# A change to a kernel

A Trainium2 kernel in raw Bass. Each change is traced through the code before it is run; then its result is given, and at the end why.

## The inputs

From the reference program:

~~~python
D_MODEL = 1024
BATCH = 1
SEQ = 512
DEPTH = 2
DEC_BATCH = 8
DEC_SEQ = 1
PAST_LEN = 2048
PAGE_SIZE = 128
N_A_LAYERS = DEPTH // 2
N_B_LAYERS = DEPTH - N_A_LAYERS
HEAD_DIM = 64
D_MEM = D_MODEL // 4
N_MEM_HEADS = D_MEM // HEAD_DIM
N_MEM_TOK = 256
D_RNN = D_MODEL - D_MEM
N_LRU_BLOCKS = D_RNN // HEAD_DIM
LRU_BLOCK = D_RNN // N_LRU_BLOCKS
CONV_W = 4
LRU_C = 8.0
N_HEADS = D_RNN // HEAD_DIM
N_KV_GROUPS = 4
HEADS_PER_GROUP = N_HEADS // N_KV_GROUPS
CMP_LEN = 32
CMP_STRIDE = 16
CMP_HID = 2 * HEAD_DIM
SEL_LEN = 64
N_SEL = 16
WINDOW = 512
N_BUCKETS = 32
MAX_DISTANCE = 1024
N_GROUPS = 4
EXPERTS_PER_GROUP = 8
N_EXPERTS = N_GROUPS * EXPERTS_PER_GROUP
D_EXPERT = 128
TOP_K_IN_GROUP = 2
ALPHA = (2 * DEPTH) ** 0.25
BETA = (8 * DEPTH) ** -0.25
Q_BLOCK = 128
LN_EPS = 1e-5
NEG = -1e30
FORCE = 1e9
SCALE = HEAD_DIM ** -0.5
D_IN_A = 2 * D_RNN + D_MEM
D_IN_B = N_HEADS * HEAD_DIM + 3 * N_HEADS + D_MEM
D_KV_SHARED = 3 * 2 * N_KV_GROUPS * HEAD_DIM
~~~

The reference program's inputs, by name, type and shape:

~~~text
x_prompt: float32 [1, 512, 1024]
x_sample: float32 [8, 1, 1024]
mem_prompt: float32 [1, 256, 1024]
cache_cmp_kv: float32 [160, 128, 2, 4, 64]
cache_slc_kv: float32 [160, 128, 2, 4, 64]
cache_win_kv: float32 [8, 512, 2, 4, 64]
cache_mem_kv: float32 [2, 8, 256, 2, 4, 64]
state_lru_h: float32 [1, 8, 768]
state_conv: float32 [1, 8, 3, 768]
page_table: int32 [8, 16]
w_in_a: float32 [1, 1024, 1792]
conv_w: float32 [1, 4, 768]
conv_b: float32 [1, 768]
w_rg: float32 [1, 12, 64, 64]
b_rg: float32 [1, 768]
w_ig: float32 [1, 12, 64, 64]
b_ig: float32 [1, 768]
lru_lambda: float32 [1, 768]
w_in_b: float32 [1, 1024, 1060]
w_kv_shared: float32 [1024, 1536]
cmp_pe: float32 [2, 32, 64]
cmp_w1: float32 [2, 2048, 128]
cmp_b1: float32 [2, 128]
cmp_w2: float32 [2, 128, 64]
rel_bias: float32 [32, 12]
w_mem_kv: float32 [2, 1024, 512]
w_out: float32 [2, 1024, 1024]
ln1_g: float32 [2, 1024]
ln1_b: float32 [2, 1024]
ln2_g: float32 [2, 1024]
ln2_b: float32 [2, 1024]
w_router_g: float32 [2, 1024, 4]
b_router_g: float32 [2, 4]
w_router_e: float32 [2, 1024, 32]
b_router_e: float32 [2, 32]
w_exp_gate: float32 [2, 32, 1024, 128]
w_exp_up: float32 [2, 32, 1024, 128]
w_exp_down: float32 [2, 32, 128, 1024]
~~~

## The kernel

This version passes the check below. Parts that the changes do not touch are left out, as marked.

~~~python
import math
from contextlib import ExitStack
import numpy as np
import concourse.bass as bass
from concourse import mybir
F32 = mybir.dt.float32
I32 = mybir.dt.int32
ALU = mybir.AluOpType
ACT = mybir.ActivationFunctionType
AX = mybir.AxisListType
P = 128
D = 1024
KT = D // P
T = 512
B = 8
TOK = T + B
HALF = TOK // 2
QT = T // P
# ... lines 19 to 21 left out
GRP = 4
HPG = 3
NH = GRP * HPG
RNN = 6
PAGES = 16
NPOOL = 160
NC = 127
NCP = 31
PAST = 2048
# ... lines 31 to 33 left out
EGRP = 4
EPG = 8
# ... lines 36 to 40 left out
RING = 6
ROWS = B * NH
# ... lines 43 to 47 left out
C_INB = C_KV + 12
C_OUT1 = C_INB + 9
# ... lines 50 to 60 left out
NPK = _n
# ... lines 62 to 64 left out
def attention_jobs():
    jobs = [(0, qt, "mem", h) for qt in range(QT) for h in range(4)]
    for qt in range(QT):
        for h in range(NH):
            jobs += [(1, qt, br, h) for br in ("cmp", "slc", "win")]
        jobs += [(1, qt, "mem", h) for h in range(4)]
# ... lines 71 to 76 stand in the diff
    return bass.AP(tensor=ap.tensor, offset=ap.offset, ap=dims)
def dram_rows(ap, n):
    return bass.AP(tensor=ap.tensor, offset=ap.offset, ap=[[0, n]] + [list(x) for x in ap.ap][1:])
def build(nc, dr):
    ctx = ExitStack()
    with ctx:
        def sb(name, shape, dt=F32):
            return ctx.enter_context(nc.sbuf_tensor("sb_" + name, shape, dt))
        def sem(name):
            return ctx.enter_context(nc.semaphore(name))
        ring = sb("ring", [P, RING, D])
        X = sb("X", [P, KT, TOK])
        R = sb("R", [P, KT, TOK])
        MIX = sb("MIX", [P, KT, TOK])
        compK = sb("compK", [P, B, 2, P])
# ... lines 92 to 98 stand in the diff
        onesD = sb("onesD", [P, P])
        wr = sb("wr", [P, 2, KT, 36])
        rb = sb("rb", [P, 2, 36])
        tabx = sb("tabx", [33, NH])
        tab96 = sb("tab96", [32, ROWS])
        cover = sb("cover", [P, NSB])
        w2s = sb("w2s", [P, 2, 64])
        pages = sb("pages", [1, P], I32)
# ... lines 107 to 116 left out
        PS = ctx.enter_context(nc.psum_tensor("PS", [P, 8, 512], F32))
        def ar(off, *dims):
            n = int(np.prod(dims))
            assert off + n <= AR, (off, dims)
            v = arena[:, off:off + n]
            if len(dims) == 1:
                return v
            names = "abcde"[:len(dims)]
            pat = f"p ({' '.join(names)}) -> p {' '.join(names)}"
            return v.rearrange(pat, **{names[i]: dims[i] for i in range(1, len(dims))})
# ... lines 127 to 129 left out
        Rf = R[:, :, :].rearrange("p a b -> p (a b)")
        Mf = MIX[:, :, :].rearrange("p a b -> p (a b)")
        memT = Mf[:, 0:2048].rearrange("p (k t) -> p k t", k=KT)
# ... lines 133 to 158 left out
        kvb1 = ar(12976, 4096)
        L96 = ar(17072, PAST + 8)
# ... lines 161 to 167 stand in the diff
        vrow_parts = [(0, 0, B, Mf[0:1, 0:2048]), (1, 0, 6, Mf[0:1, 2048:3584]), (1, 6, B, Mf[0:1, 3640:4152])]
        def vrow(i, b, pair):
            for part, b0, b1, v in vrow_parts:
                if part == i and b0 <= b < b1:
                    a = (b - b0) * 256 + pair * P
                    return v[:, a:a + P]
        TH = ar(10800, NH, T)
# ... lines 175 to 177 left out
        mixTM = [ar(20016 + 1024 * i, D) for i in range(2)]
# ... lines 179 to 206 left out
        XT = [ar(5300 + D * i, KT, P) for i in range(2)]
        xg = [ar(7348 + D * i, D) for i in range(2)]
# ... lines 209 to 218 stand in the diff
        rd_stored = sem("rd_stored")
        memset_done = sem("memset_done")
        w_land = [sem(f"w_land{i}") for i in range(RING)]
        w_used = sem("w_used")
# ... lines 223 to 225 left out
        tab_moved = sem("tab_moved")
        cc_land = [sem("cc_land0"), sem("cc_land1")]
# ... lines 228 to 249 left out
        v_done = sem("v_done")
        o_done = sem("o_done")
# ... lines 252 to 257 stand in the diff
        dm_t, dm_pt, dm_out = sem("dm_turned"), sem("dm_moved"), sem("dm_out")
        dc_s, dc_max, dc_exp, dc_p = sem("dc_scores"), sem("dc_max"), sem("dc_exp"), sem("dc_probs")
        dc_t, dc_sum, dc_imp = sem("dc_turned"), sem("dc_headsum"), sem("dc_importance")
        ds_s, ds_max, ds_exp, ds_p = sem("ds_scores"), sem("ds_max"), sem("ds_exp"), sem("ds_probs")
        ds_t, ds_pt, ds_o, ds_out = sem("ds_turned"), sem("ds_moved"), sem("ds_values"), sem("ds_out")
# ... lines 263 to 304 left out
        th_in = sem("th_in")
# ... lines 306 to 308 left out
        def at_least(eng, s, v):
            if not (isinstance(v, int) and v <= 0):
                eng.wait_ge(s, v)
# ... lines 312 to 314 left out
        def lin_moved(eng, i):
            at_least(eng, lin_act, lin_engine[:max(i, 0)].count("act"))
            at_least(eng, lin_dve, lin_engine[:max(i, 0)].count("dve"))
# ... lines 318 to 320 left out
        tiles5 = [(i * P, P) for i in range(QT)] + [(T, B)]
        def halves(ap):
            return ap.rearrange("p (h t) -> p h t", h=2)
        FILLS = ([("mem", 0)] * 4 + [("mem", 1)] * 4 + [("slck", b) for b in range(B)] +
# ... lines 325 to 333 stand in the diff
        def job_nk(j):
            layer, qt, br, h = JOBS[j]
            return {"cmp": NCP, "mem": MEM}.get(br, (qt + 1) * P)
        def job_place(j):
            layer, qt, br, h = JOBS[j]
            qs = slice(qt * P, qt * P + P)
            if br == "mem":
                r0, pair = 64 * (h % 2), h // 2
                return (mq0, mq1)[layer][r0:r0 + 64, pair, qs], memK[r0:r0 + 64, layer, pair, :]
            g, hh = divmod(h, HPG)
            r0, pair = 64 * (g % 2), g // 2
# ... lines 345 to 348 left out
        def job_value(j, kt):
            layer, qt, br, h = JOBS[j]
# ... lines 351 to 356 left out
        def job_column(j):
            layer, qt, br, h = JOBS[j]
            if br == "mem":
                return (0 if layer == 0 else 768) + h * 64
            g, hh = divmod(h, HPG)
            return ((g // 2) * HPG + hh) * P + 64 * (g % 2)
# ... lines 363 to 368 stand in the diff
            return 3 * u + 4 - (2 if isinstance(b, int) and b * 16 + u == UNITS - 1 else 0)
        block = ctx.enter_context(nc.Block())
        @block.sync
        def _(sp):
            sp.dma_start(pages[:], dr["pages"]).then_inc(pages_in, 16)
            def slot_free(c):
                at_least(sp, w_used, c - RING + 1)
            def load_chunk(c):
                slot_free(c)
                row = c if c < C_MOE0 else c - 3 * (UNITS - EXPERTS)
                sp.dma_start(ring[:, c % RING, :], dr["wstream"][row]).then_inc(w_land[c % RING], 16)
            def fill_pages(buf, landed, pool, b):
                for j in range(PAGES):
                    pg = sp.value_load(pages[0:1, bass.ds(b * PAGES + j, 1)], min_val=0, max_val=NPOOL - 1)
                    sp.dma_start(buf[:, j], pool[bass.ds(pg, 1)].rearrange("o p j -> (o p) j")).then_inc(landed, 16)
            ccf = [v.rearrange("p a b c -> p a (b c)") for v in ccb]
# ... lines 385 to 394 stand in the diff
                    fill_pages(ccf[u], cc_land[u], dr["cc"], i * 2 + 2 + u)
            for c in range(C_INA, C_OUT0):
                load_chunk(c)
            def mem_fills(layer):
                for n, (kind, b0) in enumerate((("k", 0), ("k", 4), ("v", 0), ("v", 4))):
                    f = 4 * layer + n
                    at_least(sp, kv_used, f - 1)
                    sp.dma_start(mem_half[f % 2], dr["mem" + kind][layer, b0:b0 + 4].rearrange("b p x -> p b x")
                                 ).then_inc(kv_land[f % 2], 16)
            sp.wait_ge(gmm_done, 12)
# ... lines 405 to 407 left out
            def moe_loads(layer):
                c0 = C_MOE[layer]
                if layer == 0:
                    sp.wait_ge(lin_dve, KT)
                    sp.dma_start(w1h, dr["w1h"]).then_inc(w1h_in, 16)
                for rt in range(NRT):
                    sp.wait_ge(xs_moved, 2 * (NRT * layer + rt) + 2)
                    sp.dma_start(dr["x_tm"][rt * RT:rt * RT + RT], rows_tm[rt][0:RT]).then_inc(x_stored, 16)
                sp.wait_ge(slots_ready, 1 + layer)
# ... lines 417 to 419 left out
                def load(u, part, at, b):
                    c = c0 + (gate_place(u, b) + part if part < 2 else down_place(u, b))
                    sp.wait_ge(w_used, b * 48 + (c - RING + 1))
# ... lines 423 to 436 left out
                with sp.Fori(1, 3) as b:
# ... lines 438 to 440 left out
            for c in range(C_KV, C_OUT1):
                load_chunk(c)
# ... lines 443 to 462 stand in the diff
        @block.gpsimd
        def _(pool):
            pool.dma_start(dr["o_winold"], dr["winnat"][:, 1:, :]).then_inc(stores, 16)
            pool.wait_ge(tab_moved, 1)
            pool.dma_start(dr["rd"], rrow).then_inc(rd_stored, 16)
            pool.wait_ge(rd_stored, 16)
            pool.dma_start(dr["rd_rows"], dram_rows(dr["rd"].rearrange("(o h) m -> o (h m)", o=1), P)
# ... lines 470 to 473 left out
            pool.wait_ge(const_in, 16 * len(CONSTS))
# ... lines 475 to 481 left out
            def moe(layer):
                pool.wait_ge(lin_dve, KT * (layer + 1))
# ... lines 484 to 509 left out
            for i, br in enumerate(("slc", "win")):
                pool.dma_start(dr["o_k"][i], KT_[br]).then_inc(stores, 16)
                pool.dma_start(dr["o_v"][i], VT_[br][:, 0:QT, :]).then_inc(stores, 16)
                pool.dma_start(dr["o_vd"][i], VT_[br][0:B, QT, :]).then_inc(stores, 16)
            pool.wait_ge(stores, 16 * 13)
            pool.wait_ge(cp_done, 2)
            for i, b0, b1, v in vrow_parts:
                pool.dma_start(v, dr["o_vd"][i, b0:b1].rearrange("(o b) c -> o (b c)", o=1)).then_inc(vrow_in, 16)
            pool.dma_start(tri[0:ROWS], dram_rows(dr["tri"], ROWS)).then_inc(tri_in, 16)
            moe(1)
            pool.wait_ge(x_ready, 4 * KT)
            pool.dma_start(dr["o_y"], X[:]).then_inc(stores, 16)
            pool.wait_ge(stores, 16 * 14)
        @block.tensor
        def _(pe):
            def fm_unit(c, src, widths):
# ... lines 526 to 532 left out
                mm.then_inc(w_used, 1)
            def tm_unit(c, src, tiles, cols):
# ... lines 535 to 537 left out
                for t, (a, n) in enumerate(tiles):
                    o = PS[0:n, bank, t * P:t * P + cols] if t < 4 else PS[0:n, bank + 1, 0:cols]
                    for k in range(KT):
# ... lines 541 to 553 stand in the diff
            mm = pe.matmul(PS[0:ROWS, 6, 0:1], tab96[:], ohd[:, PAST:PAST + 1], start=True, stop=True)
            mm.then_inc(tab_ready, 1)
            lin_moved(pe, 8)
            for i in range(4):
                mm = pe.matmul(PS[0:ROWS, i, :], tab96[:], ohd[:, i * 512:i * 512 + 512], start=True, stop=True)
            mm.then_inc(tab_ready, 1)
            pe.wait_ge(tab_moved, 3)
            for qt in range(QT):
# ... lines 562 to 571 left out
            pe.wait_ge(tab_moved, 4)
            def comp_ab(um, u, landed):
                kv = um % 2
                if kv == 0:
                    pe.wait_ge(cc_land[um // 2], landed)
# ... lines 577 to 583 left out
            def comp_w2(um, u):
# ... lines 585 to 588 left out
                for g in range(4):
                    if kv == 0:
                        r0 = 64 * (g % 2)
# ... lines 592 to 620 left out
            def sample_mem(layer):
                f = 4 * layer
                pe.wait_ge(qz_done, 1 + layer)
                for b in range(B):
# ... lines 625 to 631 left out
                    if b % 4 == 3:
                        mm.then_inc(kv_used, 1)
# ... lines 634 to 639 left out
                for b in range(B):
# ... lines 641 to 649 left out
                    if b % 4 == 3:
                        mm.then_inc(kv_used, 1)
# ... lines 652 to 662 left out
            def job_v(j):
                pe.wait_ge(pt_done, j + 1)
                at_least(pe, o_done, j - 1)
# ... lines 666 to 668 left out
                    mm = pe.matmul(PS[:, 4 + j % 2, 0:64], PTb[j % 2][0:n, kt * P:kt * P + P], job_value(j, kt),
                                   start=(kt == 0), stop=(kt == last))
# ... lines 671 to 684 stand in the diff
                        job_t(j - 1)
                    if j - 2 in js:
                        job_v(j - 2)
                    if j - 4 in js and j - 4 in LASTS:
                        mix_t(*LASTS[j - 4])
            def norm(n):
                pe.wait_ge(*((acc_done, 2 * NRT * (n // 2 + 1)) if n % 2 else (lin_dve, KT * (n // 2 + 1))))
# ... lines 692 to 700 left out
            def moe(layer):
                c0, u0, g0 = C_MOE[layer], UNITS * layer, SLOTS * layer
                def landed(c, b):
                    pe.wait_ge(w_land[c % RING], b * 128 + 16 * (c // RING + 1))
                    return c % RING
                def gate_up(u, b, part):
# ... lines 707 to 714 left out
                    mm.then_inc(w_used, 1)
                def turn_hidden(u, b):
                    pe.wait_ge(hid_done, b * 16 + (u0 + u + 1))
                    pe.transpose(PS[:, 2 + u % 2, 0:P], hidm[u % 2], ident[:]).then_inc(ht_ready, 1)
                def down(u, b):
# ... lines 720 to 725 left out
                    mm.then_inc(w_used, 1)
# ... lines 727 to 737 left out
                pe.wait_ge(x_ready, KT * (2 * layer + 1))
# ... lines 739 to 798 left out
            pe.wait_ge(mt_done, QT)
# ... lines 800 to 805 left out
            pe.wait_ge(x_ready, 2 * KT)
# ... lines 807 to 816 left out
            for kv in range(2):
                for g2 in range(2):
                    r0 = 64 * g2
# ... lines 820 to 840 left out
            first, last = (0, 0), (B - 1, 1)
            for b in range(B):
                for pair in range(2):
                    mm = pe.matmul(PS[0:ROWS, 6, 0:NC], qz(b, pair), compK[:, b, pair, 0:NC],
                                   start=(b, pair) == first, stop=(b, pair) == last)
            mm.then_inc(dc_s, 1)
            for i, br in enumerate(("slc", "win")):
                for b in range(B):
                    for pair in range(2):
                        mm = pe.matmul(PS[0:ROWS, 5, i:i + 1], qz(b, pair), KT_[br][:, pair, T + b:T + b + 1],
# ... lines 851 to 857 stand in the diff
                                       start=(b, pair) == first, stop=(b, pair) == last)
                mm.then_inc(kv_used, 1)
                if b == 1:
                    pe.wait_ge(dc_p, 1)
                    pe.transpose(PS[0:NC, 6, P:P + ROWS], Lc[0:ROWS, 0:NC], ident[0:ROWS, 0:ROWS]).then_inc(dc_t, 1)
                    pe.wait_ge(dc_sum, 1)
                    pe.matmul(PS[0:ROWS, 7, 0:NSB], S3[0:NC], cover[0:NC, :], start=True, stop=True
                              ).then_inc(dc_imp, 1)
# ... lines 866 to 872 stand in the diff
                if b % 4 == 3:
                    mm.then_inc(kv_used, 1)
            turns = ([(L96, P * t, P) for t in range(16)] + [(Lw, P * t, P) for t in range(4)] +
                     [(Lc, 0, NC), (L96, PAST, 1), (Lw, T, 1)])
            for t, (src, a, n) in enumerate(turns):
# ... lines 878 to 880 left out
                    pe.wait_ge(ds_p, 2)
                mm = pe.transpose(PS[0:n, t // 5, (t % 5) * ROWS:(t % 5) * ROWS + ROWS], src[0:ROWS, a:a + n],
# ... lines 883 to 919 stand in the diff
            norm(2)
            moe(1)
# ... lines 922 to 927 stand in the diff
            def unit_ready(c):
                act.wait_ge(w_used, c + 1)
                return lin_bank(c)
            def move(out, in_, scale=1.0):
                return act.activation(out, in_, ACT.Copy, scale=scale)
            for c in range(8):
                bank = unit_ready(c)
                layer, kv, pair = c // 4, (c // 2) % 2, c % 2
                if kv == 0:
                    move(memK[:, layer, pair, :], PS[:, bank, 0:MEM]).then_inc(lin_act, 1)
# ... lines 938 to 950 left out
            act.wait_ge(tab_moved, 5)
# ... lines 952 to 963 left out
            for c in range(C_INA, C_OUT0):
# ... lines 965 to 969 left out
                elif n < 12:
                    move(halves(xrT[:, n - 6, :]), src).then_inc(lin_act, 1)
                else:
                    move(halves(mq0[:, n - 12, :]), src, SCALE).then_inc(lin_act, 1)
            for n in range(12):
                act.wait_ge(gmm_done, n + 1)
                b0 = 4 + 2 * (n % 2)
# ... lines 977 to 982 left out
            for t in range(RNN):
                act.wait_ge(u2_done, t + 1)
                act.activation(MIX[:, t, :], MIX[:, t, :], ACT.Sqrt, scale=-1.0).then_inc(sq_done, 1)
# ... lines 986 to 989 left out
            def job_exp(j):
                act.wait_ge(max_done, j + 1)
                at_least(act, pt_ready, j - 1)
# ... lines 993 to 996 left out
            def job_pt(j):
                act.wait_ge(pt_ready, j + 1)
                at_least(act, v_done, j - 1)
# ... lines 1000 to 1013 stand in the diff
                    if j in js:
                        job_exp(j)
                    if j - 1 in js:
                        job_pt(j - 1)
                    if j - 4 in js and j - 4 in LASTS:
                        mix_move(*LASTS[j - 4])
            def norm(n):
                for hf, (a, m) in enumerate(both):
                    act.wait_ge(xm_ready, 2 * n + hf + 1)
                    act.activation(MIX[:, :, a:a + m], R[:, :, a:a + m], ACT.Square).then_inc(sqr_ready, 1)
# ... lines 1024 to 1031 left out
            def moe(layer):
                c0, u0, g0 = C_MOE[layer], UNITS * layer, SLOTS * layer
                for n in range(2 * NRT):
                    act.wait_ge(xs_ready, 2 * NRT * layer + n + 1)
                    rt, h = divmod(n, 2)
                    move(rows_tm[rt][0:RT, h * 512:h * 512 + 512], PS[0:RT, n % 4, :]).then_inc(xs_moved, 1)
# ... lines 1038 to 1041 left out
                def silu(u, b):
                    act.wait_ge(w_used, b * 48 + (c0 + gate_place(u, b) + 2))
# ... lines 1044 to 1049 left out
                def output(i, b):
                    act.wait_ge(w_used, b * 48 + (c0 + down_place(EPG * i + EPG - 1, b) + 1))
                    at_least(act, y_stored[i % 2], b * 16 + 16 * ((g0 + i) // 2))
                    move(ytm[i % 2][:, 0:512], PS[:, 4 + 2 * (i % 2), :]).then_inc(y_act, 1)
# ... lines 1054 to 1073 left out
            for n in range(12):
# ... lines 1075 to 1077 left out
                if br == 0:
                    move(halves(cmpT[:, kv, pair, :]), src).then_inc(lin_act, 1)
                elif kv == 0:
                    move(halves(KT_[("", "slc", "win")[br]][:, pair, :]), src).then_inc(lin_act, 1)
                else:
                    v = VT_[("", "slc", "win")[br]]
                    move(v[:, 0:QT, pair * P:pair * P + P], PS[:, bank, :].rearrange("p (t x) -> p t x", t=QT))
                    move(v[0:B, QT, pair * P:pair * P + P], PS[0:B, bank + 1, 0:P]).then_inc(lin_act, 1)
            for n in range(8):
                bank = unit_ready(C_INB + n)
                dst = qT[:, n, :] if n < 6 else mq1[:, n - 6, :]
                move(halves(dst), PS[:, bank:bank + 2, 0:HALF], SCALE).then_inc(lin_act, 1)
# ... lines 1090 to 1092 left out
            act.activation(gates[0:B, QT, :], PS[0:B, bank + 1, 0:36], ACT.Sigmoid).then_inc(lin_act, 1)
            lin_moved(act, lin_index[C_INB + 8] + 1)
            act.dma_start(dr["gd"], gates[0:B, QT, :]).then_inc(g_stored, 16)
            for kv in range(2):
                act.wait_ge(cp_h, kv + 1)
                act.activation(hgp[:, kv], PS[:, 4 + 2 * kv:6 + 2 * kv, 0:2 * NCP],
                               ACT.Gelu_apprx_tanh, bias=b1e[:, kv:kv + 1]).then_inc(cp_g, 1)
# ... lines 1100 to 1108 stand in the diff
            act.wait_ge(ds_max, 2)
            act.activation(Lw[0:ROWS, 0:T + 1], Lw[0:ROWS, 0:T + 1], ACT.Exp, bias=st[0:ROWS, 12:13],
                           accum_out=st[0:ROWS, 13:14]).then_inc(ds_exp, 1)
            prompt_attention(1)
# ... lines 1113 to 1116 left out
        def _(dve):
            chain = [0]
            def link(ins):
                chain[0] += 1
                ins.then_inc(dve_chain, 1)
                dve.wait_ge(dve_chain, chain[0])
            dve.memset(onesD[:], 1.0 / D).then_inc(memset_done, 1)
            dve.memset(tabx[32:33, :], NEG).then_inc(memset_done, 1)
            dve.wait_ge(const_in, 16 * len(CONSTS))
# ... lines 1126 to 1128 left out
            dve.tensor_tensor(s[0], lam, s[2], ALU.max).then_inc(lam_abs, 1)
            dve.wait_ge(tab_ready, 1)
# ... lines 1131 to 1139 stand in the diff
            dve.wait_ge(tab_ready, 5)
            dve.tensor_tensor(b1e[:], PS[:, 5, 0:2], pcol("b1", 0, 2), ALU.add).then_inc(tab_moved, 1)
# ... lines 1142 to 1154 left out
            def comp_hs(kv, u):
# ... lines 1156 to 1160 left out
                dve.tensor_tensor(h[:, :, 0:NC], a[:, :, 0:NC], b[:, :, 1:NC + 1], ALU.add).then_inc(hs_done, 1)
            def comp_out(kv, u, b):
# ... lines 1163 to 1167 left out
                else:
                    dve.tensor_copy(compV[0:NC, bass.ds(b, 1), :].rearrange("p o x -> p (o x)"),
                                    PS[0:NC, 7, 0:256]).then_inc(cmp_out, 1)
# ... lines 1171 to 1194 left out
            def sample_queries(layer):
                z, q = QZM[layer], (mq0, mq1)[layer]
                link(dve.memset(z, 0.0))
                for h2 in range(2):
                    r0 = 64 * h2
# ... lines 1200 to 1204 left out
            def sample_mem(layer):
                L = LM[layer][0:MROWS]
                dve.wait_ge(kv_used, 4 * layer + 2)
# ... lines 1208 to 1215 left out
                dve.wait_ge(kv_used, 4 * layer + 4)
                for h2 in range(2):
                    r0 = 64 * h2
# ... lines 1219 to 1221 left out
            def job_max(j):
                layer, qt, br, h = JOBS[j]
# ... lines 1224 to 1226 left out
                if br == "mem":
                    dve.tensor_reduce(sj[:, 1:2], PS[:, j % 2, 0:nk], AX.X, ALU.max, negate=True).then_inc(max_done, 1)
# ... lines 1229 to 1233 left out
            def job_out(j):
                layer, qt, br, h = JOBS[j]
# ... lines 1236 to 1239 left out
                if br != "mem":
                    n = 3 * h + ("cmp", "slc", "win").index(br)
                    coef = sj[:, 4:5]
                    if br == "cmp" and qt == 0:
                        link(dve.tensor_scalar(coef, sj[:, 3:4], gates[:, qt, n:n + 1], pcol("valid", 0),
                                               ALU.mult, ALU.mult))
# ... lines 1246 to 1252 stand in the diff
                    dve.tensor_scalar(out, o, coef, None, ALU.mult).then_inc(o_done, 1)
                else:
# ... lines 1255 to 1257 left out
            def prompt_attention(layer):
                js = L_JOBS[layer]
                for j in range(js.start, js.stop + 2):
                    if j in js:
                        job_max(j)
                    if j - 2 in js:
                        job_out(j - 2)
            def out_units(c0):
                for m in range(KT):
                    dve.wait_ge(w_used, c0 + m + 1)
# ... lines 1268 to 1363 left out
            def moe(layer):
# ... lines 1365 to 1379 left out
                def output(i, b):
                    dve.wait_ge(w_used, b * 48 + (c0 + down_place(EPG * i + EPG - 1, b) + 1))
# ... lines 1382 to 1435 left out
            dve.wait_ge(x_ready, KT)
# ... lines 1437 to 1446 left out
            for g2 in range(2):
                r0 = 64 * g2
                v = QZ[r0:r0 + 64].rearrange("p (b x) -> p b x", x=204)
                for pair in range(2):
                    a = pair * 102 + g2 * HPG
                    dve.tensor_copy(v[:, :, a:a + HPG],
                                    qT[r0:r0 + 64, pair * HPG:pair * HPG + HPG, T:TOK].rearrange("p h b -> p b h"))
            sample_queries(1).then_inc(qz_done, 1)
            dve.wait_ge(stores, 16 * 13)
            sample_mem(1)
# ... lines 1457 to 1463 stand in the diff
            dve.tensor_scalar(Lc[r, 0:NC], Lc[r, 0:NC], s1(6), None, ALU.mult).then_inc(dc_p, 1)
            dve.wait_ge(dc_t, 1)
            link(dve.tensor_reduce(st[0:NC, 16:48], PS[0:NC, 6, P:P + ROWS].rearrange("p (r h) -> p r h", h=HPG),
                                   AX.X, ALU.add))
            dve.tensor_copy(S3[0:NC].rearrange("p (r h) -> p r h", h=HPG), bcast(st[0:NC, 16:48], 1, HPG)
# ... lines 1469 to 1476 left out
            link(dve.tensor_tensor(score, r1, rowc[r, NSB:2 * NSB], ALU.add))
            link(dve.tensor_tensor(cube[r], bcast(score, 0, NSB), bcast(score, 1, NSB), ALU.is_gt))
            link(dve.tensor_reduce(r1, cube[r], AX.X, ALU.add))
            link(dve.tensor_tensor(cube[r], bcast(score, 0, NSB), bcast(score, 1, NSB), ALU.is_equal))
            link(dve.tensor_tensor(cube[r], cube[r], tri[r], ALU.mult))
            link(dve.tensor_reduce(r2, cube[r], AX.X, ALU.add))
            link(dve.tensor_tensor(r1, r1, r2, ALU.add))
# ... lines 1484 to 1498 stand in the diff
                a = 8 + 4 * i
                dve.wait_ge(ds_exp, i + 1)
                link(dve.reciprocal(s1(a + 2), s1(a + 1)))
# ... lines 1502 to 1522 stand in the diff
            router(1)
# ... lines 1524 to 1539 left out
def kernel(**inputs):
# ... lines 1541 to 1558 left out
    for layer in range(2):
# ... lines 1560 to 1571 left out
    pk = np.empty((P, NPK), np.float32)
# ... lines 1573 to 1589 left out
    rowc = np.concatenate([~forced, forced * 1e9, np.arange(EGRP, 0, -1), np.arange(EPG, 0, -1)]
# ... lines 1591 to 1601 left out
    cc, cs, cw, cm = x["cache_cmp_kv"], x["cache_slc_kv"], x["cache_win_kv"], x["cache_mem_kv"]
# ... lines 1603 to 1633 left out
    dr = {k: nc.dram_tensor(k, list(v.shape), mybir.dt.from_np(v.dtype), kind="ExternalInput").ap()
          for k, v in dram.items()}
# ... lines 1636 to 1647 left out
    rows = []
# ... lines 1649 to 1660 left out
~~~

## The check

Each version is built for the chip and then run in the instruction-level simulator with its race detector on. The run must end, and the outputs must be finite and agree with the reference within bounds. A version can fail by a data race, a semaphore race, a deadlock, NaN or inf, wrong values, a read of memory that it has not written, or a refusal by the build. The simulator fills memory that was never written with NaN and refuses most reads of bytes that still belong to an earlier tile.

## Change 1, to the kernel above

~~~diff
--- before.py
+++ after.py
@@ -71,6 +71,7 @@
     return jobs
 JOBS = attention_jobs()
 L_JOBS = [range(0, 16), range(16, len(JOBS))]
+VALUE_JOBS = [16 + 18 * b + 12 for b in range(B)]
 def bcast(ap, at, n):
     dims = [list(x) for x in ap.ap]
     dims.insert(at + 1, [0, n])
@@ -92,7 +93,7 @@
         compV = sb("compV", [P, B, 256])
         memK = sb("memK", [P, 2, 2, MEM])
         memV = sb("memV", [P, 2, 2, 256])
-        bias96 = sb("bias96", [ROWS, PAST + 8])
+        bias96 = sb("bias96", [P, PAST + 8])
         pk = sb("pk", [P, NPK])
         rowc = sb("rowc", [P, ROWC])
         ident = sb("ident", [P, P])
@@ -161,7 +162,8 @@
         Lw = ar(19128, T + 8)
         Lc = ar(19648, P)
         SEL = ar(19776, 5, 36)
-        PTd = ar(20040, 25, ROWS)
+        PTs = bias96[:, 0:PAGES * ROWS].rearrange("p (t r) -> p t r", t=PAGES)
+        PTd = ar(20040, 7, ROWS)
         cube = ar(20040, NSB, NSB)
         tri = ar(21129, NSB, NSB)
         S3 = ar(22344, ROWS)
@@ -209,10 +211,11 @@
         rows_tm = [Mf[:, D * i:D * i + D] for i in range(4)] + [ar(9396, D)]
         ytm = [ar(18992 + D * i, D) for i in range(2)]
         rs = ar(4440, TOK)
-        CONSTS = [(X[:], dr["xT"]), (memT, dr["memT"]), (pk[:], dr["pk"]), (rowc[:], dram_rows(dr["rowc"], P)),
+        CONSTS = [(X[:], dr["xT"]), (pk[:], dr["pk"]), (rowc[:], dram_rows(dr["rowc"], P)),
                   (ident[:], dr["ident"]), (wr[:], dr["wr"]), (rb[:], dram_rows(dr["rb"], P)),
                   (tabx[0:32, :], dr["tab"]), (tab96[:], dr["tab96"]), (cover[0:NC, :], dr["cover"]),
                   (w2s[:], dr["w2s"]), (ohp, dr["ohp"]), (ohc, dr["ohc"]), (ohd, dr["ohd"])]
+        mem_in = sem("mem_in")
         const_in = sem("const_in")
         pages_in = sem("pages_in")
         w1_in = sem("w1_in")
@@ -252,6 +255,7 @@
         mt_ready = sem("mt_ready")
         mt_done = sem("mt_done")
         kv_land = [sem("kv_land0"), sem("kv_land1")]
+        sv_land = [sem("sv_land0"), sem("sv_land1")]
         kv_used = sem("kv_used")
         qz_done = sem("qz_done")
         dm_max, dm_exp, dm_p = sem("dm_max"), sem("dm_exp"), sem("dm_probs")
@@ -325,9 +329,14 @@
                  [("wink", 0), ("wink", 4), ("winv", 0), ("winv", 4)] + [("slcv", b) for b in range(B)])
         F_SLCK, F_WINK, F_WINV, F_SLCV = 8, 16, 18, 20
         def fill_landed(eng, f):
+            if f >= F_SLCV:
+                eng.wait_ge(sv_land[f % 2], 256 * ((f - F_SLCV) // 2 + 1))
+                return
             eng.wait_ge(kv_land[f % 2], sum(256 if FILLS[g][0][:3] == "slc" else 16 for g in range(f % 2, f + 1, 2)))
         mem_half = [Rf[:, 2048 * i:2048 * i + 2048].rearrange("p (b x) -> p b x", b=4) for i in range(2)]
-        kv_bufs = [Rf[:, 0:4096], kvb1]
+        ring4 = ring[:, 0:4, :].rearrange("p s x -> p (s x)")
+        def kv_buf(f):
+            return (ring4, Rf[:, 0:4096])[f % 2] if f >= F_SLCV else (Rf[:, 0:4096], kvb1)[f % 2]
         def job_tiles(j):
             layer, qt, br, h = JOBS[j]
             return {"cmp": 1, "mem": 2}.get(br, qt + 1)
@@ -363,6 +372,17 @@
         def last_job(layer, qt):
             return max(j for j in L_JOBS[layer] if JOBS[j][1] == qt)
         LASTS = {last_job(layer, qt): (layer, qt) for layer in range(2) for qt in range(QT)}
+        def turns_before(layer, qt):
+            return QT + 2 * qt if layer else qt
+        def half_fill(eng, f, half):
+            kind, b = FILLS[f]
+            buf = kv_buf(f).rearrange("p (j x) -> p j x", j=PAGES)
+            js = range(8 * half, 8 * half + 8)
+            pgs = [eng.value_load(pages[0:1, bass.ds(b * PAGES + j, 1)], min_val=0, max_val=NPOOL - 1) for j in js]
+            eng.wait_ge(kv_used, max(f - 1, 8) if f < F_SLCV else {0: 8, 1: F_WINV + 1}.get(f - F_SLCV, f - 1))
+            for j, pg in zip(js, pgs):
+                eng.dma_start(buf[:, j], dr[kind][bass.ds(pg, 1)].rearrange("o p j -> (o p) j")
+                              ).then_inc((sv_land if f >= F_SLCV else kv_land)[f % 2], 16)
         def gate_place(u, b):
             return 3 * u - 1 if u else 0
         def down_place(u, b):
@@ -385,10 +405,10 @@
             for c in range(RING):
                 load_chunk(c)
             sp.wait_ge(pages_in, 16)
-            for b in range(2):
-                fill_pages(ccf[b], cc_land[b], dr["cc"], b)
+            fill_pages(ccf[0], cc_land[0], dr["cc"], 0)
             load_chunk(6)
             load_chunk(7)
+            fill_pages(ccf[1], cc_land[1], dr["cc"], 1)
             with sp.Fori(0, 3) as i:
                 for u in range(2):
                     sp.wait_ge(cmp_ab, i * 4 + 2 * u + 2)
@@ -443,20 +463,27 @@
             sp.wait_ge(x_ready, 2 * KT)
             mem_fills(1)
             sp.wait_ge(cp_done, 2)
-            for f in range(8, len(FILLS)):
+            for f in range(8, F_SLCV):
                 kind, b0 = FILLS[f]
-                buf, landed = kv_bufs[f % 2], kv_land[f % 2]
-                sp.wait_ge(kv_used, max(f - 1, 8))
+                buf, landed = kv_buf(f), kv_land[f % 2]
                 if kind[:3] == "slc":
-                    fill_pages(buf.rearrange("p (j x) -> p j x", j=PAGES), landed, dr[kind], b0)
+                    half_fill(sp, f, 0)
                 else:
+                    sp.wait_ge(kv_used, max(f - 1, 8))
                     sp.dma_start(buf.rearrange("p (b x) -> p b x", b=4),
                                  dr[kind][b0:b0 + 4].rearrange("b p x -> p b x")).then_inc(landed, 16)
-            sp.wait_ge(ds_out, 1)
+            sp.wait_ge(w_used, C_OUT1)
+            for half in range(2):
+                half_fill(sp, F_SLCV, half)
+            sp.wait_ge(kv_used, F_SLCV)
             sp.wait_ge(rd_stored, 32)
             rows = dr["rd_rows"]
             sp.dma_start(TH, bass.AP(tensor=rows.tensor, offset=rows.offset + 127,
                                      ap=[[NH * 640 - 1, P], [640, NH], [1, T]])).then_inc(th_in, 16)
+            for f in range(F_SLCV + 1, len(FILLS)):
+                for half in range(2):
+                    half_fill(sp, f, half)
+            sp.wait_ge(kv_used, len(FILLS))
             for c in range(C_OUT1, C_MOE1):
                 load_chunk(c)
             moe_loads(1)
@@ -541,13 +568,14 @@
                         mm = pe.matmul(o, src[:, k, a:a + n], ring[:, c % RING, k * P:k * P + cols],
                                        start=(k == 0), stop=(k == KT - 1))
                 mm.then_inc(w_used, 1)
-            pe.wait_ge(const_in, 16 * len(CONSTS))
-            pe.wait_ge(memset_done, 2)
+            pe.wait_ge(mem_in, 16)
             for c in range(8):
                 if c % 4 < 2:
                     fm_unit(c, memT, [(0, MEM)])
                 else:
                     tm_unit(c, memT, [(0, P), (P, P)], P)
+            pe.wait_ge(const_in, 16 * len(CONSTS))
+            pe.wait_ge(memset_done, 2)
             for i, (a, n) in enumerate(((0, 512), (512, 128))):
                 mm = pe.matmul(PS[0:NH, 4 + i, 0:n], tabx[:], ohp[:, a:a + n], start=True, stop=True)
             mm.then_inc(tab_ready, 1)
@@ -671,14 +699,17 @@
                 mm.then_inc(v_done, 1)
             def mix_t(layer, qt):
                 pe.wait_ge(o_done, last_job(layer, qt) + 1)
-                at_least(pe, mt_done, QT * layer + qt)
-                for t in range(2 if layer == 0 else KT):
-                    mm = pe.transpose(PS[:, 6 + t // 4, (t % 4) * P:(t % 4) * P + P],
-                                      mixTM[qt % 2][:, t * P:t * P + P], ident[:])
-                mm.then_inc(mt_ready, 1)
-            def prompt_attention(layer):
+                for h in range(1 + layer):
+                    at_least(pe, mt_done, turns_before(layer, qt) + h)
+                    for t in range(4 if layer else 2):
+                        mm = pe.transpose(PS[:, 6, t * P:t * P + P],
+                                          mixTM[qt % 2][:, (4 * h + t) * P:(4 * h + t) * P + P], ident[:])
+                    mm.then_inc(mt_ready, 1)
+            def prompt_attention(layer, selected_values=None):
                 js = L_JOBS[layer]
                 for j in range(js.start, js.stop + 4):
+                    if selected_values and j in VALUE_JOBS:
+                        selected_values(VALUE_JOBS.index(j))
                     if j in js:
                         job_s(j)
                     if j - 1 in js:
@@ -851,7 +882,7 @@
                                        start=(b, pair) == first, stop=(b, pair) == last)
             for b in range(B):
                 fill_landed(pe, F_SLCK + b)
-                v = kv_bufs[(F_SLCK + b) % 2].rearrange("p (j a k) -> p j a k", j=PAGES, a=2)
+                v = kv_buf(F_SLCK + b).rearrange("p (j a k) -> p j a k", j=PAGES, a=2)
                 for pair in range(2):
                     for q4 in range(4):
                         mm = pe.matmul(PS[0:ROWS, q4, :], qz(b, pair), v[:, 4 * q4:4 * q4 + 4, pair, :],
@@ -866,7 +897,7 @@
             for b in range(B):
                 if b % 4 == 0:
                     fill_landed(pe, F_WINK + b // 4)
-                v = kv_bufs[(F_WINK + b // 4) % 2].rearrange("p (b j a k) -> p b j a k", b=4, j=4, a=2)[:, b % 4]
+                v = kv_buf(F_WINK + b // 4).rearrange("p (b j a k) -> p b j a k", b=4, j=4, a=2)[:, b % 4]
                 for pair in range(2):
                     mm = pe.matmul(PS[0:ROWS, 4, :], qz(b, pair), v[:, :, pair, :],
                                    start=(b, pair) == first, stop=(b, pair) == last)
@@ -883,37 +914,37 @@
                                   ident[0:ROWS, 0:ROWS])
             mm.then_inc(ds_t, 1)
             pe.wait_ge(ds_pt, 1)
-            def values(lhsT, tile, rows, b, pair, start=False, stop=False):
+            def values(lhsT, probs, b, pair, start=False, stop=False):
                 n = b * 12 + pair * 6
-                return pe.matmul(PS[:, 5, n:n + 6], lhsT, PTd[0:rows, tile, n:n + 6], start=start, stop=stop,
+                return pe.matmul(PS[:, 7, n:n + 6], lhsT, probs[:, n:n + 6], start=start, stop=stop,
                                  skip_group_check=True)
             for b in range(B):
                 for pair in range(2):
-                    values(compV[0:NC, b, pair * P:pair * P + P], 20, NC, b, pair, start=(b, pair) == first)
+                    values(compV[0:NC, b, pair * P:pair * P + P], PTd[0:NC, 4], b, pair, start=(b, pair) == first)
             pe.wait_ge(vrow_in, 48)
             for i in range(2):
                 for b in range(B):
                     for pair in range(2):
-                        values(vrow(i, b, pair), 21 + i, 1, b, pair)
+                        values(vrow(i, b, pair), PTd[0:1, 5 + i], b, pair)
             for b in range(B):
                 if b % 4 == 0:
                     fill_landed(pe, F_WINV + b // 4)
-                v = kv_bufs[(F_WINV + b // 4) % 2].rearrange("p (b j x) -> p b j x", b=4, j=4)[:, b % 4]
+                v = kv_buf(F_WINV + b // 4).rearrange("p (b j x) -> p b j x", b=4, j=4)[:, b % 4]
                 for t in range(4):
                     for pair in range(2):
-                        mm = values(v[:, t, pair * P:pair * P + P], 16 + t, P, b, pair)
+                        mm = values(v[:, t, pair * P:pair * P + P], PTd[:, t], b, pair)
                 if b % 4 == 3:
                     mm.then_inc(kv_used, 1)
-            for b in range(B):
+            def selected_values(b):
                 fill_landed(pe, F_SLCV + b)
-                v = kv_bufs[(F_SLCV + b) % 2].rearrange("p (j x) -> p j x", j=PAGES)
+                v = kv_buf(F_SLCV + b).rearrange("p (j x) -> p j x", j=PAGES)
                 for t in range(PAGES):
                     for pair in range(2):
-                        mm = values(v[:, t, pair * P:pair * P + P], t, P, b, pair,
+                        mm = values(v[:, t, pair * P:pair * P + P], PTs[:, t], b, pair,
                                     stop=(b == B - 1 and t == PAGES - 1))
                 mm.then_inc(kv_used, 1)
-            prompt_attention(1)
-            pe.wait_ge(mt_done, 2 * QT)
+            prompt_attention(1, selected_values)
+            pe.wait_ge(mt_done, 3 * QT)
             pe.wait_ge(ds_out, 1)
             for c in range(C_OUT1, C_MOE1):
                 fm_unit(c, MIX, both)
@@ -922,6 +953,7 @@
             norm(3)
         @block.scalar
         def _(act):
+            act.dma_start(memT, dr["memT"]).then_inc(mem_in, 16)
             for dst, src in CONSTS:
                 act.dma_start(dst, src).then_inc(const_in, 16)
             act.dma_start(w1p, dr["w1p"]).then_inc(w1_in, 16)
@@ -1000,14 +1032,15 @@
                 n, w = min(P, job_nk(j)), P * job_tiles(j)
                 move(PTb[j % 2][0:n, 0:w], PS[0:n, 2 + j % 2, 0:w]).then_inc(pt_done, 1)
             def mix_move(layer, qt):
-                act.wait_ge(mt_ready, QT * layer + qt + 1)
                 qs = slice(qt * P, qt * P + P)
                 if layer == 0:
+                    act.wait_ge(mt_ready, qt + 1)
                     move(MIX[:, 6:8, qs], PS[:, 6, 0:MEM].rearrange("p (t x) -> p t x", t=2)).then_inc(mt_done, 1)
                 else:
                     for i in range(2):
-                        mv = move(MIX[:, 4 * i:4 * i + 4, qs], PS[:, 6 + i, :].rearrange("p (t x) -> p t x", t=4))
-                    mv.then_inc(mt_done, 1)
+                        act.wait_ge(mt_ready, turns_before(layer, qt) + i + 1)
+                        move(MIX[:, 4 * i:4 * i + 4, qs], PS[:, 6, :].rearrange("p (t x) -> p t x", t=4)
+                             ).then_inc(mt_done, 1)
             def prompt_attention(layer):
                 js = L_JOBS[layer]
                 for j in range(js.start, js.stop + 4):
@@ -1100,9 +1133,14 @@
             act.wait_ge(g_stored, 16)
             act.dma_start(g96[0:ROWS], dr["gd"].rearrange("b (h x) -> (b h) x", x=3)).then_inc(g96_in, 16)
             sample_mem(1)
+            act.wait_ge(pages_in, 16)
+            half_fill(act, F_SLCK, 1)
+            half_fill(act, F_SLCK + 1, 1)
             act.wait_ge(dc_max, 1)
             act.activation(Lc[0:ROWS, 0:NC], Lc[0:ROWS, 0:NC], ACT.Exp, bias=st[0:ROWS, 4:5],
                            accum_out=st[0:ROWS, 5:6]).then_inc(dc_exp, 1)
+            for f in range(F_SLCK + 2, F_SLCK + B):
+                half_fill(act, f, 1)
             act.wait_ge(ds_max, 1)
             act.activation(L96[0:ROWS, 0:PAST + 1], L96[0:ROWS, 0:PAST + 1], ACT.Exp, bias=st[0:ROWS, 8:9],
                            accum_out=st[0:ROWS, 9:10]).then_inc(ds_exp, 1)
@@ -1131,9 +1169,9 @@
             dve.tensor_copy(rrow[:, 0:512], PS[0:NH, 4, 0:512])
             dve.tensor_copy(rrow[:, 512:640], PS[0:NH, 5, 0:128]).then_inc(tab_moved, 1)
             dve.wait_ge(tab_ready, 2)
-            dve.tensor_copy(bias96[:, PAST:PAST + 1], PS[0:ROWS, 6, 0:1]).then_inc(tab_moved, 1)
+            dve.tensor_copy(bias96[0:ROWS, PAST:PAST + 1], PS[0:ROWS, 6, 0:1]).then_inc(tab_moved, 1)
             dve.wait_ge(tab_ready, 3)
-            dve.tensor_copy(bias96[:, 0:PAST].rearrange("p (a b) -> p a b", a=4), PS[0:ROWS, 0:4, :]
+            dve.tensor_copy(bias96[0:ROWS, 0:PAST].rearrange("p (a b) -> p a b", a=4), PS[0:ROWS, 0:4, :]
                             ).then_inc(tab_moved, 1)
             dve.wait_ge(tab_ready, 4)
             dve.tensor_copy(cmpB.rearrange("p a b c -> p a (b c)"), PS[:, 0:4, 0:NCP * NH]).then_inc(tab_moved, 1)
@@ -1246,7 +1284,7 @@
                     else:
                         link(dve.tensor_scalar(coef, sj[:, 3:4], gates[:, qt, n:n + 1], None, ALU.mult))
                 if j == L_JOBS[layer].start or j - 1 in LASTS:
-                    at_least(dve, mt_ready, QT * layer + qt - 1)
+                    at_least(dve, mt_ready, turns_before(layer, max(qt - 1, 0)))
                 out = mixTM[qt % 2][:, job_column(j):job_column(j) + 64]
                 o = PS[:, 4 + j % 2, 0:64]
                 if br in ("mem", "cmp"):
@@ -1457,7 +1495,7 @@
             dve.wait_ge(dc_s, 1)
             r = slice(0, ROWS)
             s1 = lambda i: st[r, i:i + 1]
-            link(dve.tensor_tensor(Lc[r, 0:NC], PS[r, 6, 0:NC], bias96[:, 31:31 + 16 * (NC - 1) + 1:16], ALU.add))
+            link(dve.tensor_tensor(Lc[r, 0:NC], PS[r, 6, 0:NC], bias96[0:ROWS, 31:31 + 16 * (NC - 1) + 1:16], ALU.add))
             dve.tensor_reduce(s1(4), Lc[r, 0:NC], AX.X, ALU.max, negate=True).then_inc(dc_max, 1)
             dve.wait_ge(dc_exp, 1)
             link(dve.reciprocal(s1(6), s1(5)))
@@ -1484,15 +1522,15 @@
             link(dve.tensor_scalar(sel, r1, float(NSEL), NEG, ALU.is_ge, ALU.mult))
             dve.wait_ge(kv_used, F_SLCK + B)
             link(dve.tensor_tensor(L96[r, 0:PAST].rearrange("p (a b) -> p a b", a=4), PS[r, 0:4, :],
-                                   bias96[:, 0:PAST].rearrange("p (a b) -> p a b", a=4), ALU.add))
+                                   bias96[0:ROWS, 0:PAST].rearrange("p (a b) -> p a b", a=4), ALU.add))
             link(dve.tensor_tensor(L96[r, 0:PAST].rearrange("p (s x) -> p s x", x=64),
                                    L96[r, 0:PAST].rearrange("p (s x) -> p s x", x=64),
                                    bcast(sel[:, 0:NSB - 1], 1, 64), ALU.add))
-            link(dve.tensor_tensor(L96[r, PAST:PAST + 1], PS[r, 5, 0:1], bias96[:, PAST:PAST + 1], ALU.add))
+            link(dve.tensor_tensor(L96[r, PAST:PAST + 1], PS[r, 5, 0:1], bias96[0:ROWS, PAST:PAST + 1], ALU.add))
             dve.tensor_reduce(s1(8), L96[r, 0:PAST + 1], AX.X, ALU.max, negate=True).then_inc(ds_max, 1)
             dve.wait_ge(kv_used, F_WINK + 2)
-            link(dve.tensor_tensor(Lw[r, 0:T], PS[r, 4, :], bias96[:, PAST - T:PAST], ALU.add))
-            link(dve.tensor_tensor(Lw[r, T:T + 1], PS[r, 5, 1:2], bias96[:, PAST:PAST + 1], ALU.add))
+            link(dve.tensor_tensor(Lw[r, 0:T], PS[r, 4, :], bias96[0:ROWS, PAST - T:PAST], ALU.add))
+            link(dve.tensor_tensor(Lw[r, T:T + 1], PS[r, 5, 1:2], bias96[0:ROWS, PAST:PAST + 1], ALU.add))
             link(dve.memset(Lw[r, 0:1], NEG))
             dve.tensor_reduce(s1(12), Lw[r, 0:T + 1], AX.X, ALU.max, negate=True).then_inc(ds_max, 1)
             for i, (L, n) in enumerate(((L96, PAST + 1), (Lw, T + 1))):
@@ -1502,21 +1540,23 @@
                 link(dve.tensor_tensor(s1(a + 3), s1(a + 2), g96[r, i + 1:i + 2], ALU.mult))
                 dve.tensor_scalar(L[r, 0:n], L[r, 0:n], s1(a + 3), None, ALU.mult).then_inc(ds_p, 1)
             dve.wait_ge(ds_t, 1)
-            dve.tensor_copy(PTd[:, 0:20].rearrange("p (a b) x -> p a (b x)", a=4), PS[:, 0:4, 0:5 * ROWS])
-            dve.tensor_copy(PTd[0:NC, 20], PS[0:NC, 4, 0:ROWS])
-            dve.tensor_copy(PTd[0:1, 21:23].rearrange("p a x -> p (a x)"), PS[0:1, 4, ROWS:3 * ROWS]
+            dve.tensor_copy(PTs[:, 0:15].rearrange("p (a b) x -> p a (b x)", a=3), PS[:, 0:3, 0:5 * ROWS])
+            dve.tensor_copy(PTs[:, 15], PS[:, 3, 0:ROWS])
+            dve.tensor_copy(PTd[:, 0:4].rearrange("p a x -> p (a x)"), PS[:, 3, ROWS:5 * ROWS])
+            dve.tensor_copy(PTd[0:NC, 4], PS[0:NC, 4, 0:ROWS])
+            dve.tensor_copy(PTd[0:1, 5:7].rearrange("p a x -> p (a x)"), PS[0:1, 4, ROWS:3 * ROWS]
                             ).then_inc(ds_pt, 1)
+            dve.wait_ge(th_in, 16)
+            prompt_attention(1)
             dve.wait_ge(kv_used, len(FILLS))
             for g2 in range(2):
                 r0 = 64 * g2
-                v = PS[r0:r0 + 64, 5, 0:ROWS].rearrange("p (b x) -> p b x", x=NH)
+                v = PS[r0:r0 + 64, 7, 0:ROWS].rearrange("p (b x) -> p b x", x=NH)
                 for pair in range(2):
                     a = pair * 6 + g2 * HPG
                     ins = dve.tensor_copy(MIX[r0:r0 + 64, pair * HPG:pair * HPG + HPG, T:TOK],
                                           v[:, :, a:a + HPG].rearrange("p b h -> p h b"))
             ins.then_inc(ds_out, 1)
-            dve.wait_ge(th_in, 16)
-            prompt_attention(1)
             out_units(C_OUT1)
             norm(2)
             dve.wait_ge(x_ready, 3 * KT)
~~~

### Trace

1. Hunks in order.
- VALUE_JOBS: 16 + 18b + 12, i.e. 28, 46, ..., 154.
- `bias96`: now declared on P partitions. `PTs` is an alias of its first 1536 columns, and `PTd` shrinks from 25 to 7 tiles at 20040.
- memT leaves CONSTS and gets `mem_in`.
- `sv_land` pair, `fill_landed` branch for f >= 20, `ring4`, `kv_buf`.
- `turns_before`, `half_fill`.
- SP: ccf[1] is filled after chunks 6 and 7; fills 8..15 are split with ACT; fill 20 goes to the ring; TH is loaded after kv_used 20; fills 21..27 follow.
- PE: early units wait only `mem_in`; `mix_t` uses bank 6 alone; values move to bank 7; selected values run inside the prompt loop.
- ACT: memT load, two-step `mix_move`, its half fills.
- DVE: bias96 slices, new copies after `ds_t`, the prompt before the kv_used 28 wait.

2. Early part. Can PE read memT before it lands? `pe.wait_ge(mem_in, 16)` precedes unit 0. The `tabx`, `ohp` and `tab96` matmuls stand after the moved `const_in` and `memset_done` waits. CONSTS has one entry fewer, and every waiter uses `len(CONSTS)`. `load_chunk(6)` needs w_used 1 and `load_chunk(7)` needs w_used 2. PE supplies these from memT and chunks 0 and 1, which do not depend on ccf[1]. No cycle.

3. Space. bias96 keeps its free size of 2056. PTs needs 16*96 = 1536 columns, which fits. PTd spans 20040..20712. The SBUF row cost is unchanged, because allocation reserves all partitions.

4. Split fills 8..15. Each half is 8 DMAs * 16 = 128, and two halves give the 256 that `fill_landed` sums. Could fill 10 raise kv_land[0] while PE waits for fill 8? Both engines wait kv_used 9 for f=10, and PE gives that only after the whole of fill 8 has landed and been read. The wait therefore equals the whole total, and no other increment can meet it. For f=8 and 9 both engines wait kv_used 8.

5. SP also waits `cp_done, 2` before fill 8; ACT does not. Does ACT overrun compression data at kvb1 (12976..17072)? The incrementing line is left out. PE's `sample_mem(1)` waits `qz_done` 2, which DVE gives after its compression section, and kv_used 8 comes at the end of that sample_mem. A cp_done from PE, DVE or ACT in program position would thus already be ordered. Nothing printed opens a gap.

6. ACT cycle check. ACT issues halves 8 and 9, then waits `dc_max`. DVE gives that from `dc_s`, which PE raises before fill 8. PE blocks on `dc_p` at b=1, after fill 9, whose ACT half is already issued. ACT then exponentiates and goes on to f=10 (kv_used 9) through f=15 (kv_used 14). `ds_max` needs kv_used 16, after all of these. `pages` is covered on ACT by `act.wait_ge(pages_in, 16)`. This order is live.

7. Windows. f=16 waits 15, f=17 waits 16, f=18 (Rf) waits 17 and f=19 (kvb1) waits 18. Each is the consumption of the fill two back.

8. Selected fills. f=20 overwrites ring slots 0..3 after `sp.wait_ge(w_used, C_OUT1)`, so every earlier chunk has been read. f=21 goes to Rf after kv_used 19, i.e. after fill 18. f=22 waits 21, which `selected_values(0)` gives; f=27 waits 26. Thresholds on sv_land: f=20 -> 256, f=21 -> 256, f=22 -> 512, f=27 -> 1024. Each matches 16 DMAs of 16 per fill. The C_OUT1 chunks load only after kv_used 28, so ring4 is not reused early. DVE's out units follow the same wait, so R is free then.

9. TH spans 10800 + 6144 = 16944, across kvb1 but below L96 at 17072. The old `ds_out` wait is gone. kv_used 20 means PE has read fill 19. PE had also waited `ds_p` and `ds_pt`, so the DVE users of QZ, g96 and scores are behind. The TH load is ordered.

10. Transposed copies. 23 turns, five per bank: tiles 0..14 are banks 0..2, 15 is bank 3 column 0, 16..19 are bank 3 columns 96..479, and 20..22 are bank 4. The five copies match, as do the value indices PTd 0..3, 4, 5 and 6. Shapes: [128,3,480], [128,96], [128,384], [127,96], [1,192]. PTs overwrites bias96, whose printed readers are earlier, linked DVE instructions. Each PSUM source goes to SBUF on DVE, which is legal.

11. mixTM[0] is 20016..21040 and covers PTd. Does DVE's first `job_out` destroy PTd under PE? DVE waits `th_in`, whose DMA follows kv_used 20. All reads of PTd (compression, vrow, window) precede that increment on PE. Selected values read PTs only.

12. Bank 7. Its previous content, the importance matmul, was read by DVE before `ds_p`. The first value matmul starts the bank. The Trainium skill's PSUM page says a first matmul clears bits over the whole bank on the quadrants written; later columns find clear bits and overwrite, then accumulate. Only one start exists. Printed prompt jobs write banks j%2, 2+j%2, 4+j%2 and 6, so none clears bank 7 between b=0 and b=7. DVE reads it after kv_used 28, and PE's output units wait `ds_out`. Before the prompt, banks 0..4 were freed through `ds_pt`.

13. mix_t counts. Layer 0 gives mt_ready and mt_done 1..4. Layer 1, qt=0: PE waits mt_done 4, raises mt_ready to 5, waits mt_done 5, raises 6. ACT waits 5, moves, then waits 6 and moves. Middle, qt=2: 8, 9. Last, qt=3: 10 and 11 before, 12 after, equal to `3 * QT`.

14. Can PE's wait between the halves lock? PE at iteration j has already issued job_s(j), job_t(j-1) and job_v(j-2). ACT needs max_done for j and pt_ready for j-1, then reaches `mix_move` in the same iteration. DVE's job_max(j) needs nothing later. DVE's reuse wait at qt=2 is turns_before(1,1) = 6, the end of qt=0, which is exactly mixTM[0]'s last use; at qt=3 it is 8.

15. Is the prompt free to start? DVE needs th_in, and SP needs kv_used 20, which PE raises before the prompt. Layer 1 jobs run 16..175, so all eight VALUE_JOBS fall inside. SP supplies fills 21..27 with no need beyond PE's own earlier increments. DVE's kv_used 28 comes from job 154, while PE waits `ds_out` only after the loop. This is acyclic.

16. MIX. The sample columns T:TOK of tiles 0 to 5 are written after the prompt; `mix_move` writes only 0..511. vrow rows in Mf are read by PE before the first mix_t, so mix_move comes later.

17. The prompt's score and PTb placements are left out. A buffer in Rf would clash with fills 21..27, but no printed line puts one there.

18. Weighing: no printed line yields a fault. The riskiest new access is the prompt writing mixTM[0] over PTd, closed by `dve.wait_ge(th_in, 16)` behind SP's `kv_used, F_SLCV`. The forecast is a pass, with remaining doubt over hidden arena placements.

Verdict before the run: it passes the check (chance of passing: 87 in 100).

### Result

The version passed the check.

## Why change 1 passed

A near version failed with a semaphore race:

~~~text
SemaphoreRace: PE (I-10296) waits for semaphore $145 kv_land0 >= 1120, which can be met by SP (I-3542) (incremented it to 1120) and also by SP (I-3771) (incremented it to 1376): on hardware the wait may pass after either.
~~~

From that version to this one:

~~~diff
--- before.py
+++ after.py
@@ -256,4 +256,5 @@
         mt_done = sem("mt_done")
         kv_land = [sem("kv_land0"), sem("kv_land1")]
+        sv_land = [sem("sv_land0"), sem("sv_land1")]
         kv_used = sem("kv_used")
         qz_done = sem("qz_done")
@@ -329,4 +330,7 @@
         F_SLCK, F_WINK, F_WINV, F_SLCV = 8, 16, 18, 20
         def fill_landed(eng, f):
+            if f >= F_SLCV:
+                eng.wait_ge(sv_land[f % 2], 256 * ((f - F_SLCV) // 2 + 1))
+                return
             eng.wait_ge(kv_land[f % 2], sum(256 if FILLS[g][0][:3] == "slc" else 16 for g in range(f % 2, f + 1, 2)))
         mem_half = [Rf[:, 2048 * i:2048 * i + 2048].rearrange("p (b x) -> p b x", b=4) for i in range(2)]
@@ -379,5 +383,5 @@
             for j, pg in zip(js, pgs):
                 eng.dma_start(buf[:, j], dr[kind][bass.ds(pg, 1)].rearrange("o p j -> (o p) j")
-                              ).then_inc(kv_land[f % 2], 16)
+                              ).then_inc((sv_land if f >= F_SLCV else kv_land)[f % 2], 16)
         def gate_place(u, b):
             return 3 * u - 1 if u else 0
~~~

The fragile place is fill 20. It goes to `ring4`, so `half_fill` gives it only `{0: 8, 1: F_WINV + 1}`, that is kv_used 8, and SP adds `sp.wait_ge(w_used, C_OUT1)`. SP's preceding wait, for fill 19, is kv_used 18, which shows fills 0..17 read. None of these shows that PE has passed its wait for fill 18, or that fill 18 has landed.

On kv_land0, fills 0, 2, 4 and 6 add 64. Fills 8, 10, 12 and 14 add 1024, and fills 16 and 18 add 32, giving 1120: fill 18's threshold. With fill 20 on the same semaphore the total becomes 1376. Those are the two values in the near version's message, so its increments could meet PE's 1120 before fill 18 had landed. The message decides that such a wait is refused. The Trainium skill's DMA page supports it: two DMAs in flight on one semaphore can fill each other's count.

Here `(sv_land if f >= F_SLCV else kv_land)[f % 2]` and the new branch in `fill_landed` move fills 20..27 away. On `sv_land[0]`, fill 22 waits kv_used 21, so PE has passed fill 20's 256. On `sv_land[1]`, fill 23 waits kv_used 22, after fill 21's use. Within kv_land, the split fills wait `max(f - 1, 8)`, the use of the fill two back, which keeps both issuers in step.

The trace in hindsight. The forecast was right. Step 8 comes nearest: it counts the sv_land thresholds 256, 256, 512 and 1024 correctly. It never asks whether fill 20 could meet the wait for fill 18, which is why the second pair exists; step 4 asked that question only of fill 10. Step 18 named the PTd overwrite as the riskiest access instead. Step 5 rests on the left-out `cp_done` increment, and step 12 on the left-out DVE read of the importance matmul in bank 7. Step 17 leaves score and arena placements open. The pass settles those doubts for the simulator only; a chip was not run.

To carry over. When a prefetch is moved to a new buffer and its free-slot wait is loosened, check that each waiter for an earlier fill on the same completion semaphore has already passed, or that the increments it counts have all come before the new ones; the old buffer-reuse wait may have been what kept the counts apart.
